# A change to a kernel

A Trainium2 kernel in Tile. Each change is traced through the code before it is run; then its result is given, and at the end why.

## The inputs

From the reference program:

~~~python
D_MODEL = 1024
BATCH = 1
SEQ = 1024
DEPTH = 2
HEAD_DIM = 64
GRID_W = 64
NA_HEADS = 4
SW_HEADS = 6
SW_KV_HEADS = 2
AX_HEADS = 6
AX_KV_HEADS = 2
MIX_WIDTH = (NA_HEADS + SW_HEADS + AX_HEADS) * HEAD_DIM
NA_WIN_ROWS = 8
NA_WIN_COLS = 16
SW_RADIUS = 128
BLOCK = 128
T5_BUCKETS = 32
T5_MAX_DIST = 128
ROPE_THETA = 10000.0
FFN_HIDDEN = ((8 * D_MODEL + 3 * 256 - 1) // (3 * 256)) * 256
IN_SPLITS = (NA_HEADS * HEAD_DIM, NA_HEADS * HEAD_DIM, NA_HEADS * HEAD_DIM,
             SW_HEADS * HEAD_DIM, SW_KV_HEADS * HEAD_DIM, SW_KV_HEADS * HEAD_DIM,
             AX_HEADS * HEAD_DIM, AX_KV_HEADS * HEAD_DIM, AX_KV_HEADS * HEAD_DIM)
IN_WIDTH = sum(IN_SPLITS)
GROUP_WIDTHS = (NA_HEADS * HEAD_DIM, SW_HEADS * HEAD_DIM, AX_HEADS * HEAD_DIM)
EPS = 1e-6
NEG_INF = -1e30
kernel_name = "hybrid_parallel_heads_encoder"
_drawn_inputs = setup_inputs
def setup_inputs(seed: int = 0) -> dict:
    key = jax.random.key(seed)
    ks = jax.random.split(key, 18)
    D = D_MODEL
    L = DEPTH
    F = FFN_HIDDEN
    def nrm(k, shape, scale):
        return jax.random.normal(k, shape, jnp.float32) * scale
    return {
        "x": nrm(ks[0], (BATCH, SEQ, D), 1.0),
        "c": nrm(ks[1], (BATCH, D), 1.0),
        "w_mod": nrm(ks[2], (L, D, 6 * D), 0.5 * D ** -0.5),
        "b_mod": nrm(ks[3], (L, 6 * D), 0.01),
        "g_attn": 1.0 + nrm(ks[4], (L, D), 0.01),
        "w_in": nrm(ks[5], (L, D, IN_WIDTH), D ** -0.5),
        "rpb_na": nrm(ks[6], (L, NA_HEADS, 2 * NA_WIN_ROWS - 1, 2 * NA_WIN_COLS - 1), 0.1),
        "sink_sw": nrm(ks[7], (L, SW_HEADS), 0.5),
        "t5_table": nrm(ks[8], (T5_BUCKETS, SW_HEADS), 0.1),
        "gq_ax": 1.0 + nrm(ks[9], (L, HEAD_DIM), 0.01),
        "gk_ax": 1.0 + nrm(ks[10], (L, HEAD_DIM), 0.01),
        "g_group": 1.0 + nrm(ks[11], (L, MIX_WIDTH), 0.01),
        "w_o": nrm(ks[12], (L, MIX_WIDTH, D), MIX_WIDTH ** -0.5),
        "g_ffn": 1.0 + nrm(ks[13], (L, D), 0.01),
        "w_gu": nrm(ks[14], (L, D, 2 * F), D ** -0.5),
        "w_down": nrm(ks[15], (L, F, D), F ** -0.5),
        "g_final": 1.0 + nrm(ks[16], (D,), 0.01),
    }
def setup_inputs(seed=0):
    import zlib
    import numpy as np
    out = dict(_drawn_inputs(seed))
    spreads = {}
    factors = {'g_attn': 8.0,
     'rpb_na': 6.647,
     'sink_sw': 8.0,
     't5_table': 7.348,
     'gq_ax': 8.0,
     'gk_ax': 8.0,
     'g_group': 8.0,
     'g_ffn': 8.0,
     'g_final': 5.791}
    for name, (base, spread) in spreads.items():
        noise = np.random.default_rng([zlib.crc32(name.encode()), seed]).standard_normal(out[name].shape)
        drawn = base * np.exp(spread * noise) if base else spread * noise
        out[name] = __import__('jax').numpy.asarray(drawn.astype(out[name].dtype))
    for name, factor in factors.items():
        out[name] = (out[name] * factor).astype(out[name].dtype)
    return out
~~~

## The kernel

This version passes the check below. Parts that the changes do not touch are left out, as marked.

~~~python
from contextlib import ExitStack
import numpy as np
import concourse.bass as bass
from concourse import mybir
from concourse._compat import with_exitstack
from concourse.masks import make_identity
F32 = mybir.dt.float32
F32R = mybir.dt.float32r
AF = mybir.ActivationFunctionType
ALU = mybir.AluOpType
AX = mybir.AxisListType
PSUM = bass.MemoryType.PSUM
DRAM = bass.MemoryType.DRAM
P = 128
D = 1024
S = 1024
KC = D // P
H = 512
FF = 2816
NF = FF // P
EPS = 1e-6
# ... lines 22 to 29 stand in the diff
    return ap.to_broadcast(shape)
# ... lines 31 to 37 stand in the diff
            kw["space"] = space
            if space == PSUM:
                kw.pop("side")
        cm = tc.tile_pool(**kw)
        p = cm.__enter__()
        return cm, p
    def close(cm):
        cm.__exit__(None, None, None)
    cp = ctx.enter_context(tc.tile_pool(name="const", bufs=1))
    wp = ctx.enter_context(tc.tile_pool(name="weights", bufs=1))
    dp = ctx.enter_context(tc.tile_pool(name="dram", bufs=1, space=DRAM))
    ident = cp.tile([P, P], F32, name="ident")
# ... lines 50 to 52 left out
    ones = cp.tile([P, 1], F32, name="ones")
    dve.memset(ones, 1.0)
    epst = cp.tile([P, 1], F32, name="epst")
    dve.memset(epst, EPS)
    condT = cp.tile([P, KC], F32, name="condT")
# ... lines 58 to 61 left out
    xd = dp.tile([P, KC, S], F32, name="xd")
    qkd = dp.tile([8, 2, 2, 64, S], F32, name="qkd")
    zAd = dp.tile([4, P, 23, 64], F32, name="zAd")
    skA = [dp.tile([64, 1860], F32, name=f"skA{l}") for l in range(2)]
    skB = dp.tile([6, P, 512], F32, name="skB")
    biasB = dp.tile([6, P, 384], F32, name="biasB")
    def stage():
        return wp.tile([P, 1024], F32, name="wst", tag="wst", bufs=2)
    def parts(t, a):
        return t if a == 1 else t.rearrange("p (a b) -> p a b", a=a)
    def split_tile(st, a=1, hl=None, eng=None):
        pl, tag, bufs = hl or (wp, "whl", 8)
        hi = pl.tile([P, 1024], F32R, name="whi", tag=tag, bufs=bufs)
        lo = pl.tile([P, 1024], F32R, name="wlo", tag=tag, bufs=bufs)
        act.copy(hi, st)
        (eng or pool).tensor_tensor(out=lo, in0=st, in1=f32(hi), op=ALU.subtract)
        return parts(hi, a), parts(lo, a)
    def split_w(src, a=1, hl=None, eng=None):
        st = stage()
        for dst, s in src(parts(st, a)):
            sp.dma_start(dst, s)
        return split_tile(st, a, hl, eng)
    def w_in_src(l, cols, kp):
        def src(v):
            rows = A["w_in"][l, 2 * kp * P : (2 * kp + 2) * P, :]
            rows = rows.rearrange("(k p) n -> p k n", p=P)
            o = 0
            for a, b in cols:
                yield v[:, :, o : o + b - a], rows[:, :, a:b]
                o += b - a
        return src
    C_COLS = [(1408, 1920)]
    V_COLS = [(512, 768), (1280, 1408), (1920, 2048)]
# ... lines 95 to 98 left out
    def w_rows(w, r0, hl=None):
        return split_w(lambda v: [(v, w[r0 : r0 + P, :])], 1, hl)
    def mm3(ps, ah, al, bh, bl, first, last):
        pe.matmul(ps, ah, bh, start=first, stop=False)
        pe.matmul(ps, al, bh, start=False, stop=False)
        pe.matmul(ps, ah, bl, start=False, stop=last)
    def mod_finish(l, g, ps, cols=slice(0, 8)):
# ... lines 106 to 117 left out
    def mod_step(l, g, k, acc, shared):
        st = (
            wp.tile([P, 1024], F32, name="wmt", tag="whl", bufs=8) if shared else stage()
        )
        sp.dma_start(st, A["w_mod"][l, k * P : (k + 1) * P, g * 1024 : (g + 1) * 1024])
        ck = condT[:, k : k + 1]
        if k == 0:
            dve.tensor_scalar(out=acc, in0=st, scalar1=ck, scalar2=None, op0=ALU.mult)
        else:
            dve.scalar_tensor_tensor(
                out=acc, in0=st, scalar=ck, in1=acc, op0=ALU.mult, op1=ALU.add
            )
    def mod_columns(l, g, acc, psp, tag="mm"):
        ps = psp.tile([P, 512], F32, name="ps_mod", tag=tag)
        for n in range(8):
            pe.matmul(
                ps[:, n : n + 1], acc[:, n * P : (n + 1) * P], ones, start=True, stop=True
            )
        mod_finish(l, g, ps[:, 0:8])
    def acc_tile():
        return cp.tile([P, 1024], F32, name="acc", tag="acc")
    todo = [(0, g) for g in (2, 3, 4, 5)] + [(1, g) for g in range(6)]
    going = [0, None]
    def mod_next(psp, shared=False):
        if not todo:
            return
        l, g = todo[0]
        k = going[0]
        if k == 0:
            going[1] = cp.tile([P, 1024], F32, name="acc", tag="acc")
        mod_step(l, g, k, going[1], shared)
        going[0] += 1
        if k == KC - 1:
            mod_columns(l, g, going[1], psp)
            todo.pop(0)
            going[0] = 0
    def square_sum(ntp, xt, half, eng=None):
        ssq = ntp.tile([P, H], F32, name="ssq", tag="ssq", bufs=2)
        c = slice(half * H, (half + 1) * H)
        for n in range(KC):
            if n == 0:
                act.activation(ssq, xt[:, n, c], AF.Square)
                continue
            sq = ntp.tile([P, H], F32, name="sq", tag="sq", bufs=2)
            act.activation(sq, xt[:, n, c], AF.Square)
            (eng or dve).tensor_tensor(out=ssq, in0=ssq, in1=sq, op=ALU.add)
        return ssq
    def rstd_cols(ssqs, width, nt, sp_, psp, tag="mm"):
        ps = psp.tile([P, 512], F32, name="ps_st", tag=tag)
        for j in range(nt):
            for i, s in enumerate(ssqs):
                pe.matmul(
                    ps[:, j : j + 1],
                    s[:, j * P : (j + 1) * P],
                    ones,
                    start=(i == 0),
                    stop=(i == len(ssqs) - 1),
                )
        r = sp_.tile([P, 8], F32, name="rstd", tag="rstd", bufs=2)
        act.activation(r[:, :nt], ps[:, :nt], AF.Sqrt, bias=epst, scale=1.0 / width)
        dve.reciprocal(r[:, :nt], r[:, :nt])
        return r
    def spread(r, j0, psp, tag="mm"):
        ps = psp.tile([P, 512], F32, name="ps_r", tag=tag)
        for j in range(4):
            pe.transpose(
                ps[:, j * P : (j + 1) * P], bc(r[:, j0 + j : j0 + j + 1], [P, P]), ident
            )
        return ps
    def h_chunk(ntp, rows, xt, half, n, l, o, sh0, hh, hl, on_pool):
        c = slice(half * H, (half + 1) * H)
        t = ntp.tile([P, H], F32, name="nt", tag="nt", bufs=3)
        sh = mods[l][:, sh0 + n : sh0 + n + 1]
        dve.scalar_tensor_tensor(
            out=t, in0=xt[:, n, c], scalar=gsc[l][:, o + n : o + n + 1], in1=rows,
            op0=ALU.mult, op1=ALU.mult,
        )
        act.activation(hh[:, n, c], t, AF.Identity, bias=sh)
        if on_pool:
            pool.tensor_scalar(
                out=t, in0=t, scalar1=1.0, scalar2=sh, op0=ALU.mult, op1=ALU.add
            )
            pool.tensor_tensor(out=hl[:, n, c], in0=t, in1=f32(hh[:, n, c]), op=ALU.subtract)
        else:
            dve.scalar_tensor_tensor(
                out=hl[:, n, c], in0=t, scalar=sh, in1=f32(hh[:, n, c]),
                op0=ALU.add, op1=ALU.subtract,
            )
    def norm_h(ntp, psp, xt, half, l, o, sh0, hh, hl):
        ssq = square_sum(ntp, xt, half)
        rows = spread(rstd_cols([ssq], D, 4, ntp, psp), 0, psp)
        for n in range(KC):
            h_chunk(ntp, rows, xt, half, n, l, o, sh0, hh, hl, n % 2)
    ps_cm, psl = open_pool("ps0", bufs=8, space=PSUM)
    x_cm, xp = open_pool("x", side="left")
    xt = xp.tile([P, KC, S], F32, name="xt")
    h_cm, hp = open_pool("h", side="right")
# ... lines 215 to 293 stand in the diff
            mm3(
# ... lines 295 to 306 stand in the diff
        sp.dma_start(
            skA[l], bc(A["rpb_na"][l].rearrange("h i d -> (h i d)")[None, :], [64, 1860])
        )
    close(st_cm)
    for l in range(2):
        last_layer = l == 1
# ... lines 313 to 341 stand in the diff
            ts_ = slice(t * P, (t + 1) * P)
            ps = psl.tile([P, 512], F32, name="ps_c", tag="mm")
            for k in range(KC):
# ... lines 345 to 361 stand in the diff
                out=q,
                in0=ps.rearrange("p (h d) -> p h d", h=8),
                in1=bc(r8[:, :, None], [P, 8, 64]),
# ... lines 365 to 372 stand in the diff
            q5 = q.rearrange("p h (a b f) -> p h a b f", a=2, b=2)
            t5_ = t2.rearrange("p h (a b f) -> p h a b f", a=2, b=2)
            s4 = cst[:, 1, :].rearrange("p (a b f) -> p a b f", a=2, b=2)
            for b in range(2):
                pool.tensor_tensor(
                    out=t5_[:, :, :, b, :],
                    in0=q5[:, :, :, 1 - b, :],
# ... lines 380 to 398 stand in the diff
            for g in range(2):
                pq = psl.tile([P, 4, P], F32R, name="pq", tag="mm")
                for i in range(4):
# ... lines 402 to 419 stand in the diff
            for k in range(KC):
                wh, wl = wV[k // 2]
                mm3(ps, hh[:, k, ts_], hl[:, k, ts_], wh[:, k % 2], wl[:, k % 2], k == 0, k == 7)
            return ps
        def v_split(t, ps):
            p3 = ps.rearrange("p (h d) -> p h d", h=8)
            act.copy(vs[:, t, :, 0:64], p3)
# ... lines 427 to 438 stand in the diff
            oneh = ct.tile([32, 512], F32R, name="oneh")
# ... lines 440 to 487 stand in the diff
                    z[hf * 64 : hf * 64 + 64],
                    bass.AP(
                        tensor=skA[l].tensor,
                        offset=skA[l].offset + 15 + h * 465 + 31 * (1 - hf),
                        ap=[[1859, 64], [31, 14], [1, 64]],
                    ),
                )
# ... lines 495 to 509 stand in the diff
                    mm3(ps, wh[:, k], wl[:, k], hh[:, k, c], hl[:, k, c], k == 0, k == 7)
                o = ab.tile([P, 2, H], F32, name="qko", tag="qko", bufs=2)
                ob = ab.tile([P, H], F32R, name="qkh", tag="qkh", bufs=2)
                act.activation(o[:, 0, :], ps, AF.Copy, scale=-0.125 if isq else 1.0)
                act.activation(ob, ps, AF.Copy, scale=-0.125 if isq else 1.0)
                dve.tensor_tensor(
                    out=o[:, 1, :], in0=o[:, 0, :], in1=f32(ob), op=ALU.subtract
                )
                if l == 0:
                    mod_next(psl, shared=True)
                for j in range(2):
                    sp.dma_start(
                        qkd[oc, j, :, :, c].rearrange("z p t -> p z t"),
                        o[j * 64 : j * 64 + 64],
                    )
        close(ab_cm)
        close(h_cm)
        close(ps_cm)
        y_cm, yp = open_pool("y", side="right")
        y = yp.tile([P, 8, S], F32, name="y")
        at_cm, atp = open_pool("att", side="right")
        psS_cm, psS = open_pool("psS", bufs=2, space=PSUM)
        psT_cm, psT = open_pool("psT", bufs=PS_T, space=PSUM)
        psV_cm, psV = open_pool("psV", bufs=4 - PS_T, space=PSUM)
        edge = [
            atp.tile([P, 2, 2, 256], F32R, name="edge", tag="edge", bufs=2) for _ in range(2)
# ... lines 536 to 564 left out
        class Pair:
            def __init__(self, row, vh, p):
                self.row, self.vh, self.p = row, vh, p
                self.rs = rs_tile()
# ... lines 569 to 585 left out
            def combine(self):
                r0 = (self.row % 2) * 64
                o0 = 64 - r0
                half = self.p // 2
                t = atp.tile([P, H], F32, name="cmb", tag="cmb", bufs=1)
                act.copy(t[r0 : r0 + 64], self.pvt[o0 : o0 + 64])
                dve.tensor_tensor(
                    out=y[r0 : r0 + 64, self.row // 2, half * H : (half + 1) * H],
                    in0=self.pvt[r0 : r0 + 64],
                    in1=t[r0 : r0 + 64],
                    op=ALU.add,
                )
        open_pv = [None]
# ... lines 599 to 606 stand in the diff
                j = 2 * self.p + c
                s = psS.tile([P, 1024], F32, name="sC", tag="S")
                for kb in range(2):
                    ks = slice(kb * 512, (kb + 1) * 512)
# ... lines 611 to 624 left out
            def turn(self, c):
# ... lines 626 to 628 left out
                for kb in range(2):
                    T = t_tile()
                    for i in range(4):
                        kc = kb * 4 + i
                        pe.transpose(T[:, i, :], self.pr[c][:, kc * P : (kc + 1) * P], ident)
                    split_pt(T, self.pt[kb][0][:, :, cc], self.pt[kb][1][:, :, cc])
            def pv(self, part):
                self.products(
                    [
                        (kb * 4 + i, self.pt[kb][0][:, i, :], self.pt[kb][1][:, i, :])
                        for kb in range(2)
                        for i in range(4)
# ... lines 641 to 661 stand in the diff
            def __init__(self, h, p, head):
                super().__init__(h, h, p)
                self.hd = head
                self.inner = p in (1, 2)
                self.pr = [None, None]
            def qk(self, c):
                rs, z, j = self.rs, self.hd.z, 2 * self.p + c
                s = psS.tile([P, 2, 512], F32, name="sA", tag="S")
                pr = self.pr[c] = pr_tile()
                if self.inner:
                    k0 = P * (j - 2)
                    parts = [(s[:, 0, :288], k0, 288), (s[:, 1, :288], k0 + 288, 288)]
# ... lines 674 to 679 left out
                else:
                    parts = [(s[:, 0, :], 0 if self.p == 0 else 512, 512)]
# ... lines 682 to 695 left out
                act.activation(
                    pw, pw, AF.Exp, bias=rs[:, c : c + 1], scale=-1.0,
                    accum_out=rs[:, 2 + c : 3 + c],
# ... lines 699 to 701 left out
            def turn(self, c):
# ... lines 703 to 712 left out
                if c and self.inner:
# ... lines 714 to 716 left out
                    pe.transpose(T[:, 1, :], self.pr[1][:, 512:640], ident)
# ... lines 718 to 720 left out
            def pv(self, part):
                k0 = {0: 0, 1: 1, 2: 3, 3: 4}[self.p]
                movs = [(k0 + i, self.pt[0][:, i, :], self.pt[1][:, i, :]) for i in range(4)]
                if self.inner:
                    e = self.e
                    movs.append((k0 - 1, e[:, 0, 0, :], e[:, 1, 0, :]))
                    movs.append((k0 + 4, e[:, 0, 1, :], e[:, 1, 1, :]))
# ... lines 728 to 735 stand in the diff
                sp.dma_start(self.z, biasB[h])
        class PairB(Pair):
            def __init__(self, h, p, group, head):
                super().__init__(4 + h, 4 + h // 3, p)
                self.gr, self.hd, self.h = group, head, h
                self.left, self.right = p > 0, p < 3
            def qk(self, c):
# ... lines 743 to 764 left out
                act.activation(
                    pr[:, c, a : b + 1], pr[:, c, a : b + 1], AF.Exp, bias=rs[:, c : c + 1],
                    scale=-1.0, accum_out=rs[:, 2 + c : 3 + c],
# ... lines 768 to 807 left out
        def norm_sum(chunks, ss, last):
            n = chunks[last]
            for half in range(2):
# ... lines 811 to 814 left out
                sq = atp.tile([P, H], F32, name="gsq", tag="cmb", bufs=1)
                act.activation(sq, y[:, n, c], AF.Square)
                pool.tensor_tensor(out=ss[:, c], in0=ss[:, c], in1=sq, op=ALU.add)
        def norm_scale(chunks, r):
            for half in range(2):
                c = slice(half * H, (half + 1) * H)
                ps = spread(r, 4 * half, psT, tag="T")
                rb = atp.tile([P, H], F32, name="rb", tag="rb", bufs=2)
# ... lines 823 to 827 left out
        for h in range(6):
            for p in range(4):
                stream.append((lambda h=h, p=p: PairC(h, p), None))
        for h in range(4):
            for p in range(4):
                stream.append((lambda h=h, p=p: PairA(h, p, heads["A", h]), None))
        for h in range(6):
            for p in range(4):
                stream.append(
                    (lambda h=h, p=p: PairB(h, p, heads["G", h // 3], heads["B", h]), None)
                )
# ... lines 839 to 847 stand in the diff
        norms = {
            23: ((5, 6, 7), 384.0), 39: ((0, 1), 256.0), 63: ((2, 3, 4), 384.0),
# ... lines 850 to 888 left out
        ps_cm, psl = open_pool("ps1", bufs=8, space=PSUM)
        x_cm, xp = open_pool("x", side="left")
        xt = xp.tile([P, KC, S], F32, name="xt")
# ... lines 892 to 896 left out
        for half, pl in ((0, y0p), (1, y1p)):
            yhl.append([pl.tile([P, 8, H], F32R, name=f"yhl{half}{i}") for i in range(2)])
        korder = (5, 6, 7, 0, 1, 2, 3, 4)
        for half in range(2):
            c = slice(half * H, (half + 1) * H)
            for k in korder:
                g = vec[:, 64 + k : 65 + k]
                act.activation(yhl[half][0][:, k, :], y[:, k, c], AF.Copy, scale=g)
                dve.scalar_tensor_tensor(
                    out=yhl[half][1][:, k, :], in0=y[:, k, c], scalar=g,
                    in1=f32(yhl[half][0][:, k, :]), op0=ALU.mult, op1=ALU.subtract,
                )
        def residual(ps, n, c, g0):
            dve.scalar_tensor_tensor(
                out=xt[:, n, c], in0=ps, scalar=mod[:, g0 + n : g0 + n + 1], in1=xt[:, n, c],
                op0=ALU.mult, op1=ALU.add,
            )
        pss = [psl.tile([P, 512], F32, name="ps_o", tag="mm") for _ in range(8)]
        for ki, k in enumerate(korder):
            wh, wl = w_rows(w_o, k * P)
            if l == 0:
                mod_next(psl, shared=True)
            for n in range(KC):
                ns = slice(n * P, (n + 1) * P)
                mm3(
                    pss[n], wh[:, ns], wl[:, ns], yhl[0][0][:, k, :], yhl[0][1][:, k, :],
                    ki == 0, ki == 7,
                )
        for n in range(KC):
            residual(pss[n], n, slice(0, H), 16)
        close(y0_cm)
        close(y_cm)
        h_cm, hp = open_pool("h2", side="right")
        hh = hp.tile([P, KC, S], F32R, name="hh2")
        hl = hp.tile([P, KC, S], F32R, name="hl2")
        nt_cm, ntp = open_pool("nt", side="right")
        for n in range(KC):
            wh, wl = w_cols(w_o, n * P)
            ps = psl.tile([P, 512], F32, name="ps_o", tag="mm")
            for ki, k in enumerate(korder):
                mm3(ps, wh[:, k], wl[:, k], yhl[1][0][:, k, :], yhl[1][1][:, k, :], ki == 0, ki == 7)
            residual(ps, n, slice(H, S), 16)
        for half in range(2):
# ... lines 940 to 956 left out
        def gu_block(b):
# ... lines 958 to 967 left out
            order = [(0, 0), (0, 1), (1, 0), (1, 1)]
            if b == 0:
                order = [(0, 0), (1, 0), (0, 1), (1, 1)]
# ... lines 971 to 973 left out
        def down(b, gs, ws, half):
            c = slice(half * H, (half + 1) * H)
            for n in range(KC):
                ns = slice(n * P, (n + 1) * P)
                ps = psl.tile([P, 512], F32, name="ps_d", tag="mm")
                for i in range(2):
                    mm3(
                        ps, ws[i][0][:, ns], ws[i][1][:, ns], gs[i][0][:, c], gs[i][1][:, c],
                        i == 0, i == 1,
                    )
                residual(ps, n, c, 40)
        NB = NF // 2
        prev = None
        for b in range(NB):
            gs = gu_block(b)
            if prev is not None and b < NB - 1:
                ws = []
                for i in range(2):
                    ws.append(w_rows(w_down, (2 * prev[0] + i) * P, (ffp, "wd", 4)))
                    mod_next(psl)
                for half in range(2):
                    down(*prev, ws, half)
            elif prev is not None:
# ... lines 997 to 1003 left out
        for half in range(2):
# ... lines 1005 to 1007 left out
        if not last_layer:
            h_cm, hp = open_pool("h", side="right")
            hh = hp.tile([P, KC, S], F32R, name="hh")
            hl = hp.tile([P, KC, S], F32R, name="hl")
# ... lines 1012 to 1018 left out
    for half in range(2):
        ssq = square_sum(ntp, xt, half)
# ... lines 1021 to 1078 left out
def kernel(**inputs):
# ... lines 1080 to 1083 left out
    arrays, A, C = {}, {}, {}
# ... lines 1085 to 1087 left out
        A[name] = nc.dram_tensor(
            f"in_{name}_dram", a.shape, mybir.dt.from_np(a.dtype), kind="ExternalInput"
        ).ap()
    for name, a in _constants().items():
        arrays[f"const_{name}_dram"] = a
        C[name] = nc.dram_tensor(
# ... lines 1094 to 1100 left out
~~~

## The check

Each version is built for the chip and then run in the instruction-level simulator with its race detector on. The run must end, and the outputs must be finite and agree with the reference within bounds. A version can fail by a data race, a semaphore race, a deadlock, NaN or inf, wrong values, a read of memory that it has not written, or a refusal by the build. The simulator fills memory that was never written with NaN and refuses most reads of bytes that still belong to an earlier tile. Tile gives a tile its slot at its first write; tiles of one tag take their slots in the order in which the code first writes them, while other ready work may be reordered; a deadlock over slots is found when the kernel is built.

## Change 1, to the kernel above

~~~diff
--- before.py
+++ after.py
@@ -22,8 +22,14 @@
 MASKED = 1e30
 BIG = 3.0e38
 PS_T = 3
-class Ctx:
-    pass
+class InOrder:
+    def __init__(self, tc, engine):
+        self.tc, self.engine = tc, engine
+    def __getattr__(self, name):
+        op = getattr(self.engine, name)
+        def issue(*args, **kwargs):
+            return self.tc.keep_in_program_order(op(*args, **kwargs))
+        return issue
 def f32(ap):
     return ap.bitcast(F32)
 def bc(ap, shape):
@@ -31,7 +37,9 @@
 @with_exitstack
 def trunk(ctx: ExitStack, tc, A, C, out, dbg=None):
     nc = tc.nc
-    pe, act, dve, pool, sp = nc.tensor, nc.scalar, nc.vector, nc.gpsimd, nc.sync
+    pe, act, dve, pool, sp = (
+        InOrder(tc, e) for e in (nc.tensor, nc.scalar, nc.vector, nc.gpsimd, nc.sync)
+    )
     def open_pool(name, bufs=1, side="left", space=None):
         kw = dict(name=name, bufs=bufs, side=side, reuse_waits="tile")
         if space is not None:
@@ -215,79 +223,112 @@
     hh = hp.tile([P, KC, S], F32R, name="hh")
     hl = hp.tile([P, KC, S], F32R, name="hl")
     st_cm, stp = open_pool("start", side="right")
-    c8 = stp.tile([KC, P], F32, name="c8")
-    sp.dma_start(c8, A["c"][0].rearrange("(k p) -> k p", p=P))
-    act.activation(c8, c8, AF.Silu)
-    pst = psl.tile([P, 512], F32, name="pst", tag="mm")
-    pe.transpose(pst[:, :KC], c8, ident[:KC, :KC])
-    dve.tensor_copy(condT, pst[:, :KC])
-    for l in range(2):
+    s2_cm, stp2 = open_pool("start2", side="left")
+    def x_load(half):
+        xn = []
+        for j in range(4):
+            t = stp.tile([P, D], F32, name="xn", tag="xn", bufs=4)
+            r0 = half * H + j * P
+            sp.dma_start(t, A["x"][0, r0 : r0 + P, :])
+            xn.append(t)
+        return xn
+    def x_rms(half, xn):
+        r = stp2.tile([P, 4], F32, name="rx", tag="rx", bufs=2)
+        for j in range(4):
+            junk = stp.tile([P, D], F32, name="junk", tag="junk", bufs=1)
+            act.activation(junk, xn[j], AF.Square, accum_out=r[:, j : j + 1])
+        act.activation(r, r, AF.Sqrt, bias=epst, scale=1.0 / D)
+        dve.reciprocal(r, r)
+        ps = spread(r, 0, psl)
+        rb = stp2.tile([P, H], F32, name="rb", tag="rb", bufs=2)
+        act.copy(rb, ps)
+        return rb
+    def x_turn(half, xn, ns):
+        c = slice(half * H, (half + 1) * H)
+        for n in ns:
+            ps = psl.tile([P, 512], F32, name="ps_x", tag="mm")
+            for i in range(4):
+                pe.transpose(
+                    ps[:, i * P : (i + 1) * P], xn[i][:, n * P : (n + 1) * P], ident
+                )
+            if n % 2:
+                act.copy(xt[:, n, c], ps)
+            else:
+                dve.tensor_copy(xt[:, n, c], ps)
+    def load_vecs(l):
         v = stp.tile([72, P], F32, name="v72", tag="v72", bufs=2)
-        sp.dma_start(v[0:48], A["b_mod"][l].rearrange("(k p) -> k p", p=P))
-        sp.dma_start(v[48:56], A["g_attn"][l].rearrange("(k p) -> k p", p=P))
-        sp.dma_start(v[56:64], A["g_ffn"][l].rearrange("(k p) -> k p", p=P))
-        sp.dma_start(v[64:72], A["g_group"][l].rearrange("(k p) -> k p", p=P))
+        pool.dma_start(v[0:48], A["b_mod"][l].rearrange("(k p) -> k p", p=P))
+        pool.dma_start(v[48:56], A["g_attn"][l].rearrange("(k p) -> k p", p=P))
+        pool.dma_start(v[56:64], A["g_ffn"][l].rearrange("(k p) -> k p", p=P))
+        pool.dma_start(v[64:72], A["g_group"][l].rearrange("(k p) -> k p", p=P))
+        return v
+    def turn_vecs(l, v):
         pst = psl.tile([P, 512], F32, name="pst", tag="mm")
         pe.transpose(pst[:, :72], v, ident[:72, :72])
         dve.tensor_copy(vecs[l], pst[:, :72])
-    def x_load(half):
-        xn = []
-        for j in range(2):
-            t = stp.tile([P, 2, D], F32, name="xn", tag="xn", bufs=3)
-            r0 = half * H + j * 2 * P
-            sp.dma_start(t, A["x"][0, r0 : r0 + 2 * P, :].rearrange("(i p) d -> p i d", p=P))
-            xn.append(t)
-        return xn
-    def x_turn(half, xn):
-        for n in range(KC):
-            ps = psl.tile([P, 512], F32, name="ps_x", tag="mm")
-            for i in range(4):
-                pe.transpose(
-                    ps[:, i * P : (i + 1) * P], xn[i // 2][:, i % 2, n * P : (n + 1) * P], ident
-                )
-            if n % 2 and half == 0:
-                dve.tensor_copy(xt[:, n, half * H : (half + 1) * H], ps)
-            else:
-                act.copy(xt[:, n, half * H : (half + 1) * H], ps)
-        return square_sum(stp, xt, half, pool if half else dve)
-    def x_rows(ssq):
-        ps = spread(rstd_cols([ssq], D, 4, stp, psl), 0, psl)
-        rb = stp.tile([P, H], F32, name="rb", tag="rb", bufs=2)
-        act.copy(rb, ps)
-        return rb
-    rows = [x_rows(x_turn(0, x_load(0))), None]
-    T0 = 4
-    pssC = [psl.tile([P, 512], F32, name="ps_c", tag="mm") for _ in range(T0)]
-    wC = []
-    for n in range(KC):
-        gm = stp.tile([P, KC, 2, P], F32, name="gm", tag="gm", bufs=2)
+    def gm_load(n):
+        gm = stp.tile([P, KC, 2, P], F32, name="gm", tag="gm", bufs=3)
         for g in range(2):
             c0 = g * 1024 + n * P
             sp.dma_start(
                 gm[:, :, g, :], A["w_mod"][0, :, c0 : c0 + P].rearrange("(k p) n -> p k n", p=P)
             )
-        if n % 2 == 0:
-            wC.append(split_w(w_in_src(0, C_COLS, n // 2), 2))
-        if n == 3:
-            xn1 = x_load(1)
+        return gm
+    def gemv_block(n, gm):
         ga = stp.tile([P, 2 * P], F32, name="ga", tag="ga", bufs=2)
+        gb = stp.tile([P, 3, 2 * P], F32, name="gb", tag="gb", bufs=1)
         for k in range(KC):
             src = gm[:, k, :, :].rearrange("p g n -> p (g n)")
             ck = condT[:, k : k + 1]
             if k == 0:
                 dve.tensor_scalar(out=ga, in0=src, scalar1=ck, scalar2=None, op0=ALU.mult)
-            else:
+            elif k < 5:
                 dve.scalar_tensor_tensor(
                     out=ga, in0=src, scalar=ck, in1=ga, op0=ALU.mult, op1=ALU.add
                 )
+            else:
+                act.activation(gb[:, k - 5, :], src, AF.Copy, scale=ck)
+                if k > 5:
+                    pool.tensor_tensor(
+                        out=gb[:, 0, :], in0=gb[:, 0, :], in1=gb[:, k - 5, :], op=ALU.add
+                    )
         ps = psl.tile([P, 512], F32, name="ps_mod", tag="mm")
         for g in range(2):
-            pe.matmul(
-                ps[:, g : g + 1], ga[:, g * P : (g + 1) * P], ones, start=True, stop=True
-            )
+            for i, t in enumerate((ga, gb[:, 0, :])):
+                pe.matmul(
+                    ps[:, g : g + 1], t[:, g * P : (g + 1) * P], ones,
+                    start=(i == 0), stop=(i == 1),
+                )
         for g in range(2):
             mod_finish(0, g, ps[:, g : g + 1], slice(n, n + 1))
-        h_chunk(stp, rows[0], xt, 0, n, 0, 0, 0, hh, hl, True)
+    c8 = stp.tile([KC, P], F32, name="c8")
+    sp.dma_start(c8, A["c"][0].rearrange("(k p) -> k p", p=P))
+    xn0 = x_load(0)
+    v0 = load_vecs(0)
+    act.activation(c8, c8, AF.Silu)
+    gms = {0: gm_load(0)}
+    wC = [split_w(w_in_src(0, C_COLS, 0), 2)]
+    gms[1] = gm_load(1)
+    pst = psl.tile([P, 512], F32, name="pst", tag="mm")
+    pe.transpose(pst[:, :KC], c8, ident[:KC, :KC])
+    dve.tensor_copy(condT, pst[:, :KC])
+    x_turn(0, xn0, range(KC))
+    rows = [x_rms(0, xn0), None]
+    turn_vecs(0, v0)
+    gms[2] = gm_load(2)
+    gemv_block(0, gms.pop(0))
+    T0 = 4
+    pssC = [psl.tile([P, 512], F32, name="ps_c", tag="mm") for _ in range(T0)]
+    for n in range(KC):
+        if n % 2 == 0 and n < 6:
+            wC.append(split_w(w_in_src(0, C_COLS, n // 2 + 1), 2))
+        if n + 3 < KC:
+            gms[n + 3] = gm_load(n + 3)
+        if n == 4:
+            xn1 = x_load(1)
+        if n + 1 < KC:
+            gemv_block(n + 1, gms.pop(n + 1))
+        h_chunk(stp2, rows[0], xt, 0, n, 0, 0, 0, hh, hl, n % 2)
         wh, wl = wC[n // 2]
         for t in range(T0):
             ts_ = slice(t * P, (t + 1) * P)
@@ -295,12 +336,19 @@
                 pssC[t], hh[:, n, ts_], hl[:, n, ts_], wh[:, n % 2], wl[:, n % 2],
                 n == 0, n == KC - 1,
             )
+        if n == 4:
+            v1 = load_vecs(1)
         if n == 5:
-            ssq1 = x_turn(1, xn1)
-        if n == 7:
-            rows[1] = x_rows(ssq1)
+            x_turn(1, xn1, range(0, 4))
+        if n == 6:
+            x_turn(1, xn1, range(4, KC))
+            turn_vecs(1, v1)
+            rows[1] = x_rms(1, xn1)
     for n in range(KC):
-        h_chunk(stp, rows[1], xt, 1, n, 0, 0, 0, hh, hl, n % 2)
+        sp.dma_start(xd[:, n, 0:H], xt[:, n, 0:H])
+    for n in range(KC):
+        h_chunk(stp2, rows[1], xt, 1, n, 0, 0, 0, hh, hl, n % 2)
+    close(s2_cm)
     sp.dma_start(sinkc, bc(A["sink_sw"].rearrange("l h -> (l h)")[None, :], [P, 12]))
     dve.tensor_scalar(out=sinkc, in0=sinkc, scalar1=-1.0, scalar2=None, op0=ALU.mult)
     for l in range(2):
@@ -313,29 +361,24 @@
         w_in, w_o, w_gu, w_down = A["w_in"][l], A["w_o"][l], A["w_gu"][l], A["w_down"][l]
         mod, vec = mods[l], vecs[l]
         for n in range(KC):
-            sp.dma_start(xd[:, n, :], xt[:, n, :])
+            if l:
+                sp.dma_start(xd[:, n, :], xt[:, n, :])
+            else:
+                sp.dma_start(xd[:, n, H:S], xt[:, n, H:S])
         close(x_cm)
         qk_cm, qkp = open_pool("qk", side="left")
         ct_cm, ct = open_pool("ct", side="left")
         def qk_tile():
-            return qkp.tile([P, S], F32R, name="qk", tag="qk", bufs=10)
-        qkC = [[qk_tile() for _ in range(5)] for _ in range(2)]
+            return qkp.tile([P, 5, S], F32R, name="qk", tag="qk", bufs=2)
+        qkC = [qk_tile() for _ in range(2)]
+        sx = [ct.tile([P, 1024], F32, name="sx", tag="sx", bufs=4) for _ in range(4)]
         g8 = ct.tile([P, 8, 64], F32, name="g8")
         sp.dma_start(g8[:, 0:6, :], bc(A["gq_ax"][l][None, None, :], [P, 6, 64]))
         sp.dma_start(g8[:, 6:8, :], bc(A["gk_ax"][l][None, None, :], [P, 2, 64]))
-        pool.tensor_scalar(
-            out=g8[:, 0:6, :], in0=g8[:, 0:6, :], scalar1=0.125, scalar2=1.0,
-            op0=ALU.mult, op1=ALU.mult,
-        )
+        act.activation(g8[:, 0:6, :], g8[:, 0:6, :], AF.Copy, scale=0.125)
         if l:
             pssC = []
             wC = [split_w(w_in_src(l, C_COLS, kp), 2) for kp in range(4)]
-        sx = []
-        for kp in range(4):
-            st = ct.tile([P, 1024], F32, name="sx", tag="sx", bufs=4)
-            for dst, v in w_in_src(l, V_COLS, kp)(parts(st, 2)):
-                sp.dma_start(dst, v)
-            sx.append(st)
         def c_proj(t):
             if t < len(pssC):
                 return pssC[t]
@@ -345,17 +388,18 @@
                 wh, wl = wC[k // 2]
                 mm3(ps, hh[:, k, ts_], hl[:, k, ts_], wh[:, k % 2], wl[:, k % 2], k == 0, k == 7)
             return ps
-        def c_rope(t, ps):
+        def c_norm(t, ps):
             ts_ = slice(t * P, (t + 1) * P)
             cst = ct.tile([P, 2, 64], F32, name="cst", tag="cst", bufs=2)
             sp.dma_start(cst, C["rope"][ts_])
-            sq = ct.tile([P, 512], F32, name="csq", tag="t1", bufs=6)
+            sq = ct.tile([P, 512], F32, name="csq", tag="t1", bufs=5)
             act.activation(sq, ps, AF.Square)
             r8 = ct.tile([P, 8], F32, name="r8", tag="r8", bufs=2)
             dve.tensor_reduce(
                 out=r8, in_=sq.rearrange("p (h d) -> p h d", h=8), axis=AX.X, op=ALU.add
             )
             act.activation(r8, r8, AF.Sqrt, bias=epst, scale=1.0 / 64)
+            yield
             dve.reciprocal(r8, r8)
             q = ct.tile([P, 8, 64], F32, name="cq", tag="cq", bufs=2)
             dve.tensor_tensor(
@@ -365,8 +409,8 @@
                 op=ALU.mult,
             )
             dve.tensor_tensor(out=q, in0=q, in1=g8, op=ALU.mult)
-            t1 = ct.tile([P, 8, 64], F32, name="ct1", tag="t1", bufs=6)
-            t2 = ct.tile([P, 8, 64], F32, name="ct2", tag="t1", bufs=6)
+            t1 = ct.tile([P, 8, 64], F32, name="ct1", tag="t1", bufs=5)
+            t2 = ct.tile([P, 8, 64], F32, name="ct2", tag="t1", bufs=5)
             pool.tensor_tensor(
                 out=t1, in0=q, in1=bc(cst[:, 0:1, :], [P, 8, 64]), op=ALU.mult
             )
@@ -380,19 +424,19 @@
                     in1=bc(s4[:, None, :, b, :], [P, 8, 2, 16]),
                     op=ALU.mult,
                 )
-            dve.tensor_tensor(out=t1, in0=t1, in1=t2, op=ALU.add)
+            yield t1, t2
+        def c_split(t1):
             qn = ct.tile([P, 2, 5, 2, 64], F32R, name="qn", tag="qn", bufs=3)
-            for g in range(2):
-                tq = t1[:, 3 * g : 3 * g + 3, :]
-                tk = bc(t1[:, 6 + g : 7 + g, :], [P, 2, 64])
-                act.copy(qn[:, g, 0:3, 0, :], tq)
-                dve.tensor_tensor(
-                    out=qn[:, g, 0:3, 1, :], in0=tq, in1=f32(qn[:, g, 0:3, 0, :]), op=ALU.subtract
-                )
-                act.copy(qn[:, g, 3, :, :], tk)
-                dve.tensor_tensor(
-                    out=qn[:, g, 4, :, :], in0=tk, in1=f32(qn[:, g, 3, :, :]), op=ALU.subtract
-                )
+            tq = t1[:, 0:6, :].rearrange("p (g h) d -> p g h d", g=2)
+            tk = bc(t1[:, 6:8, None, :], [P, 2, 2, 64])
+            act.copy(qn[:, :, 0:3, 0, :], tq)
+            act.copy(qn[:, :, 3, :, :], tk)
+            dve.tensor_tensor(
+                out=qn[:, :, 0:3, 1, :], in0=tq, in1=f32(qn[:, :, 0:3, 0, :]), op=ALU.subtract
+            )
+            dve.tensor_tensor(
+                out=qn[:, :, 4, :, :], in0=tk, in1=f32(qn[:, :, 3, :, :]), op=ALU.subtract
+            )
             return qn
         def c_turn(t, qn):
             ts_ = slice(t * P, (t + 1) * P)
@@ -402,18 +446,17 @@
                     pe.transpose(
                         pq[:, i, :], qn[:, g, i, :, :].rearrange("p a d -> p (a d)"), identr
                     )
-                for i in range(4):
-                    if i % 2:
-                        act.copy(qkC[g][i][:, ts_], f32(pq[:, i, :]))
-                    else:
-                        dve.tensor_copy(qkC[g][i][:, ts_], f32(pq[:, i, :]))
+                if g:
+                    act.copy(qkC[g][:, 0:4, ts_], f32(pq))
+                else:
+                    dve.tensor_copy(qkC[g][:, 0:4, ts_], f32(pq))
             pk = psl.tile([P, 2, P], F32R, name="pk", tag="mm")
             for g in range(2):
                 pe.transpose(
                     pk[:, g, :], qn[:, g, 4, :, :].rearrange("p a d -> p (a d)"), identr
                 )
-            act.copy(qkC[0][4][:, ts_], f32(pk[:, 0, :]))
-            dve.tensor_copy(qkC[1][4][:, ts_], f32(pk[:, 1, :]))
+            act.copy(qkC[0][:, 4, ts_], f32(pk[:, 0, :]))
+            dve.tensor_copy(qkC[1][:, 4, ts_], f32(pk[:, 1, :]))
         def v_proj(t):
             ts_ = slice(t * P, (t + 1) * P)
             ps = psl.tile([P, 512], F32, name="ps_v", tag="mm")
@@ -427,12 +470,9 @@
             dve.tensor_tensor(
                 out=vs[:, t, :, 64:128], in0=p3, in1=f32(vs[:, t, :, 0:64]), op=ALU.subtract
             )
-        qns = {}
-        for t in range(8):
-            ps = c_proj(t)
-            if t > 1:
-                c_turn(t - 2, qns.pop(t - 2))
-            qns[t] = c_rope(t, ps)
+        for kp in range(4):
+            for dst, v in w_in_src(l, V_COLS, kp)(parts(sx[kp], 2)):
+                sp.dma_start(dst, v)
         if l == 0:
             t5 = ct.tile([32, 6], F32, name="t5")
             sp.dma_start(t5, A["t5_table"])
@@ -440,48 +480,71 @@
             pool.dma_start(oneh, C["onehot"])
             mB = ct.tile([P, 384], F32, name="mB")
             sp.dma_start(mB, C["maskB"])
-            for h in range(6):
-                t5b = ct.tile([32, P], F32, name="t5b", tag="t5b", bufs=2)
-                t5h = ct.tile([32, 2, P], F32R, name="t5h", tag="t5h", bufs=2)
-                pool.tensor_copy(t5b, bc(t5[:, h : h + 1], [32, P]))
-                pool.tensor_copy(t5h[:, 0, :], t5b)
-                pool.tensor_tensor(
-                    out=t5h[:, 1, :], in0=t5b, in1=f32(t5h[:, 0, :]), op=ALU.subtract
-                )
-                ps = psl.tile([P, 512], F32, name="ps_b", tag="mm")
-                for i in range(2):
-                    pe.matmul(ps, t5h[:, i, :], oneh, start=(i == 0), stop=(i == 1))
-                u = ct.tile([P, 512], F32, name="u", tag="t1", bufs=6)
-                act.copy(u, ps)
-                sp.dma_start(skB[h], u)
-                b = ct.tile([P, 384], F32, name="bB", tag="t1", bufs=6)
-                sp.dma_start(
-                    b,
-                    bass.AP(
-                        tensor=skB.tensor, offset=skB[h].offset + 127, ap=[[511, P], [1, 384]]
-                    ),
-                )
-                pool.tensor_tensor(out=b, in0=mB, in1=b, op=ALU.subtract)
-                sp.dma_start(biasB[h], b)
-        wV = [split_tile(sx[kp], 2, eng=(dve if kp % 2 else pool)) for kp in range(4)]
+            t5h = ct.tile([32, 2, 6], F32R, name="t5h")
+            dve.tensor_copy(t5h[:, 0, :], t5)
+            dve.tensor_tensor(out=t5h[:, 1, :], in0=t5, in1=f32(t5h[:, 0, :]), op=ALU.subtract)
+        def bias_row(h):
+            ps = psl.tile([P, 512], F32, name="ps_b", tag="mm")
+            for i in range(2):
+                pe.matmul(
+                    ps, bc(t5h[:, i, h : h + 1], [32, P]), oneh, start=(i == 0), stop=(i == 1)
+                )
+            u = ct.tile([P, 512], F32, name="u", tag="bB", bufs=2)
+            act.copy(u, ps)
+            sp.dma_start(skB[h], u)
+        def bias_table(h):
+            b = ct.tile([P, 384], F32, name="bB", tag="bB", bufs=2)
+            sp.dma_start(
+                b,
+                bass.AP(
+                    tensor=skB.tensor, offset=skB[h].offset + 127, ap=[[511, P], [1, 384]]
+                ),
+            )
+            pool.tensor_tensor(out=b, in0=mB, in1=b, op=ALU.subtract)
+            sp.dma_start(biasB[h], b)
+        def split_wV():
+            return [split_tile(sx[kp], 2, eng=(dve if kp % 2 else pool)) for kp in range(4)]
+        ahead = 6 if l == 0 else 0
+        psc = {t: c_proj(t) for t in range(ahead)}
+        qts, qns = {}, {}
+        early = []
+        for t in range(9):
+            if t + ahead < 8:
+                psc[t + ahead] = c_proj(t + ahead)
+            if t < 8:
+                norm = c_norm(t, psc.pop(t))
+                next(norm)
+            if l == 0 and 3 <= t <= 6:
+                early.append(v_proj(t - 3))
+            if t < 8:
+                qts[t] = next(norm)
+            if t > 0:
+                t1, t2 = qts.pop(t - 1)
+                dve.tensor_tensor(out=t1, in0=t1, in1=t2, op=ALU.add)
+                qns[t - 1] = c_split(t1)
+            if t > 1:
+                c_turn(t - 2, qns.pop(t - 2))
+            if t + ahead == 7:
+                wV = split_wV()
+            if l == 0:
+                if 1 <= t <= 6:
+                    bias_row(t - 1)
+                if 2 <= t <= 7:
+                    bias_table(t - 2)
+        while len(early) < 2:
+            early.append(v_proj(len(early)))
+        c_turn(7, qns.pop(7))
+        if l == 0:
+            early.append(v_proj(4))
+        close(ct_cm)
+        vs_cm, vsp = open_pool("vs", side="left")
+        vs = vsp.tile([P, 8, 8, P], F32R, name="vs")
         for t in range(8):
-            if t < 2:
-                c_turn(6 + t, qns.pop(6 + t))
-            if t == 2:
-                close(ct_cm)
-                vs_cm, vsp = open_pool("vs", side="left")
-                vs = vsp.tile([P, 8, 8, P], F32R, name="vs")
-                for i, ps in enumerate(early):
-                    v_split(i, ps)
-            ps = v_proj(t)
-            if t < 2:
-                early = [ps] if t == 0 else early + [ps]
-            else:
-                v_split(t, ps)
+            v_split(t, early[t] if t < len(early) else v_proj(t))
         ab_cm, ab = open_pool("ab", side="left")
         mA = ab.tile([P, 64], F32, name="mA")
         sp.dma_start(mA, C["maskA"])
-        for h in range(4):
+        def z_load(h):
             z = ab.tile([P, 14, 64], F32, name="zt", tag="zt", bufs=2)
             for hf in range(2):
                 sp.dma_start(
@@ -495,15 +558,25 @@
             pool.tensor_tensor(
                 out=z, in0=bc(mA[:, None, :], [P, 14, 64]), in1=z, op=ALU.subtract
             )
+            return z
+        def z_store(h, z):
             sp.dma_start(zAd[h, :, 0:14, :], z)
             pool.memset(z[64:128, 2, :], MASKED)
             pool.memset(z[0:64, 10, :], MASKED)
+            return z
+        def z_inner(h, z):
             sp.dma_start(zAd[h, :, 14:23, :], z[:, 2:11, :])
         for oc in range(8):
             c0 = oc * P if oc < 4 else 768 + (oc - 4) * P
             isq = oc in (0, 1, 4, 5, 6)
             wh, wl = w_cols(w_in, c0)
+            if oc < 4:
+                z = z_load(oc)
+            if 1 <= oc < 5:
+                z_inner(oc - 1, zp)
             for half in range(2):
+                if oc < 4 and half:
+                    zp = z_store(oc, z)
                 c = slice(half * H, (half + 1) * H)
                 ps = psl.tile([P, 512], F32, name="ps_ab", tag="mm")
                 for k in range(KC):
@@ -599,8 +672,9 @@
         class PairC(Pair):
             def __init__(self, h, p):
                 super().__init__(10 + h, 6 + h // 3, p)
-                self.q = qkC[h // 3][h % 3]
-                self.k = qkC[h // 3][3:]
+                g = qkC[h // 3]
+                self.q = g[:, h % 3, :]
+                self.k = [g[:, 3, :], g[:, 4, :]]
                 self.pr = [None, None]
             def qk(self, c):
                 rs = self.rs
@@ -641,21 +715,18 @@
                     ],
                     part,
                 )
-        def load_q(oc, j):
-            dst = qk_tile()
+        def load_q(dst, oc, j):
             pool.dma_start(dst, qkd[oc, j].rearrange("z p t -> (z p) t"))
             return dst
-        def load_k(oc, j):
-            res = []
+        def load_k(t, oc, j):
             for z in range(2):
-                dst = qk_tile()
-                pool.dma_start(dst, bc(qkd[oc, j, z : z + 1], [2, 64, S]))
-                res.append(dst)
-            return res
+                pool.dma_start(t[:, z, :], bc(qkd[oc, j, z : z + 1], [2, 64, S]))
+            return [t[:, 0, :], t[:, 1, :]]
         class HeadA:
             def __init__(self, h):
-                self.k = load_k(2 + h // 2, h % 2)
-                self.q = load_q(h // 2, h % 2)
+                t = qk_tile()
+                self.k = load_k(t, 2 + h // 2, h % 2)
+                self.q = load_q(t[:, 2, :], h // 2, h % 2)
                 self.z = atp.tile([P, 23, 64], F32, name="zA", tag="zA", bufs=2)
                 sp.dma_start(self.z, zAd[h])
         class PairA(Pair):
@@ -728,8 +799,12 @@
                 self.products(movs, part)
         class GroupB:
             def __init__(self, g):
-                self.k = load_k(7, g)
-                self.q = [load_q(4 + h // 2, h % 2) for h in range(3 * g, 3 * g + 3)]
+                t = qk_tile()
+                self.k = load_k(t, 7, g)
+                self.q = [
+                    load_q(t[:, 2 + h % 3, :], 4 + h // 2, h % 2)
+                    for h in range(3 * g, 3 * g + 3)
+                ]
         class HeadB:
             def __init__(self, h):
                 self.z = atp.tile([P, 384], F32, name="bz", tag="bz", bufs=2)
@@ -839,9 +914,9 @@
         preload = {}
         def at(n, key, make):
             preload.setdefault(n, []).append((key, make))
-        for n, h in ((14, 0), (18, 1), (25, 2), (29, 3)):
+        for n, h in ((14, 0), (25, 1), (29, 2), (33, 3)):
             at(n, ("A", h), lambda h=h: HeadA(h))
-        for n, g in ((36, 0), (42, 1)):
+        for n, g in ((37, 0), (41, 1)):
             at(n, ("G", g), lambda g=g: GroupB(g))
         for h in range(6):
             at(40 + 4 * h - 4, ("B", h), lambda h=h: HeadB(h))
~~~

### Trace

1. Inventory, in diff order.
 - `Ctx` becomes `InOrder`; all five engine handles are wrapped.
 - Start phase: pools `start` (right) and `start2` (left); tags `xn` 4, `junk` 1, `gm` 3, `ga` 2, `gb` 1, `rx`, `rb`, `nt`; vector loads move to the Pool queue; row statistics come from `xn`; `xd` is stored in halves.
 - Layer head: ten `qk` tiles become two of [P,5,S]; `t1` 6→5; `c_norm` becomes a generator; `c_split` is merged over groups, and `c_turn` copies slots 0:4 of a group at once.
 - Bias: `bias_row`/`bias_table`, tag `bB` 2, broadcast stationary.
 - `ahead`, `early`, `wV` order; z work interleaved.
 - `PairC`, `HeadA` and `GroupB` index the big tiles; preload moves to 14, 25, 29, 33, 37, 41.

2. `InOrder`. Each call returns `self.tc.keep_in_program_order(op(...))`, so the instruction is still traced by Tile. Could a fixed order close a cycle? Data dependencies point backward in program order, so a cycle needs a slot whose release is issued after the waiting write and depends on it. The steps below count slots that way. The method's body is not printed, so nothing is inferred from it.

3. Start space. New `start`: c8 0.5, xn 16, junk 4, v72 1, gm 24, ga 2, gb 3 = 50.5 KiB. New `start2`: nt 6, rb 4, rx tiny = about 10. Sum about 60.5. Old: c8 0.5, v72 1, xn 24, ssq and sq 8, rb 4, gm 16, ga 2, nt 6 = 61.5 and a small rstd. It shrinks. `s2_cm` closes before `x_cm`, the tile stack below it on the left.

4. Row statistics. `xn[j]` holds 128 tokens by 1024 features; `AF.Square` with `accum_out=r[:, j : j + 1]` sums a token's row into column j. Then `bias=epst, scale=1.0 / D`, reciprocal, and `spread(r, 0, psl)` reads columns 0..3, all written. The result is a row over 512 tokens in `rb`, as the old `x_rows` gave. Second half: `x_load(1)` at n=4 needs four `xn` slots; their readers, `x_turn(0)` and `x_rms(0)`, are issued before the loop. `x_turn(1)` runs chunks 0..3 at n=5 and 4..7 at n=6, before `rows[1]` is consumed. Closed.

5. GEMV. Are gms present and slots free? 0, 1, 2 load up front; `gemv_block(0)` precedes the loop. n=0 loads 3 into gm0's slot, then runs block 1; n=4 loads 7; n=6 runs block 7. k=0..4 sum in `ga`; k=5,6,7 land in `gb[:, 0..2]`, Pool adding 1 and 2 into 0. All eight terms occur once. Matmuls per g: i=0 starts, i=1 stops, and g=0 is finished before g=1 starts. The Trainium skill (PSUM) says a starting matmul clears the bank's bits but not its data, so column 0 survives. `turn_vecs(0, v0)` precedes the first `mod_finish`; `turn_vecs(1, v1)` at n=6 precedes layer 1 modulation. `h_chunk(n)` follows `gemv_block(n)` in every trip.

6. Start PSUM and weights. `pssC` holds four of eight banks; the turns and gemv rotate in the others. `wC[n // 2]`: entry 0 is made before the loop, 1 at n=0, 2 at n=2, 3 at n=4, each before its use at n=2, 4, 6. Eight `whl` tiles are then full.

7. `wV` takes those same eight slots. Does any reader of `wC` come later? Layer 0: `ahead` is 6, c_proj(6) at t=0 and c_proj(7) at t=1; `split_wV()` is at t=1, after it. Layer 1: both at t=7, in that order. First `v_proj` is t=3, or after the loop. Closed.

8. Layer 0 banks. Six C banks before the loop; c_proj(6) makes 7, norm 0 releases one: 6. t=1: 7, then 6. t=2: 5, with `pq`, `pk` and `ps_b` in the free three. t=3: v_proj makes 6, norm 3 releases to 5. t=6: one C and four V, 5. t=7: four V. After v_proj(4): five, split after `vs` opens. No trip needs a ninth bank.

9. Tag `t1` at 5: at trip t, t1 and t2 of t-1 are live, plus at most csq, ct1, ct2 of t: five at most. The pair of t-1 is released by `c_split` after. `qn` holds at most two of three. `bB`: u0; then u1, b0 at t=2; b0 takes u0's slot once `skB[0]` is stored, an earlier SP instruction; u2 takes u1's. No cycle.

10. Do the merged indices keep the meaning? `"p (g h) d -> p g h d"` gives heads 3g..3g+2; keys 6+g are doubled into slots 3 (high) and 4 (low). `c_turn` writes `qkC[g][:, 0:4, ts_]` and `[:, 4, ts_]`; `PairC` reads `h % 3`, 3, 4. All written for all eight t, with `c_turn(7)` after the loop.

11. Bias stationary. `t5h` [32,2,6] is written by DVE high then low; `bc(t5h[:, i, h : h + 1], [32, P])` gives the values the old `t5h` [32,2,P] held. The weight step of 0 lies inside the range that the Trainium skill (TensorE) lists for fast weight load. `spread` already feeds the PE a zero-step operand, though in fp32.

12. z work: z_load(1) takes the second `zt` slot before `z_inner(0, zp)`; z_inner(1) uses the `zp` set in trip 1; oc=4 drains the fourth. The memsets follow the read by the first store, and Tile tracks that order.

13. `xd`: halves 0:H and H:S are both stored before `close(x_cm)`; xt is not changed between.

14. Preload slots. C group 0 ends with pair 11, A0 at 14. Group 1 ends at 23, A1 at 25. A0 ends at 27, A2 at 29; A1 at 31, A3 at 33; A2 at 35, G0 at 37; A3 at 39, G1 at 41. Each comes two or more after the slot's last pair and before its own first pair (24, 28, 32, 36, 40, 52). Could a Pool DMA wait on a pv issued later that needs Pool? The stream driver is left out. The old preload at 25 already needed group 1 key tiles, released by pair 23: the same distance of two, though there the scheduler was free to reorder. Not shown to fail.

15. Weighing. No data, slot or index fault follows from the printed lines. The riskiest access is the Pool-queue load into a `qk` slot at 25 under fixed order; the pair distance of two closes it as far as printed. The forecast is a pass, with a slot deadlock as the main remaining doubt.

Verdict before the run: it passes the check (chance of passing: 76 in 100).

### Result

The version deadlocked.

~~~text
DeadlockException: Deadlock detected!
Tile ps_mod_6051 (needed by I-6052, InstMatmult from kernel.py::31) is waiting for a slot of tag 'mm' of pool 'ps1' (bufs=8); all of that tag's slots are held by ps_o_5802, ps_o_5803, ps_o_5804, ps_o_5805, ps_o_5806, ps_o_5807, ps_o_5808, ps_o_5809.
If the tiles on a line above must be live at the same time, raise bufs= for their tag or give some of them another tag.
  line 1172, in kernel: with _tile.TileContext(nc) as tc:
~~~

## Trying a fix

Trace steps 6 and 8 counted banks only up to the early V tiles. The message concerns pool `ps1`: `ps_o_5802` to `ps_o_5809` are the eight `pss` tiles, all eight `mm` slots. `mod_next` runs sixteen times in the `oc` loop, then once per `ki`; its 24th call, at `ki == 7`, ends group (0, 4), and `mod_columns` asks for a ninth bank. The numbers agree: 33 per earlier trip, one `acc`, six for `w_rows` and three for the step lead from 5810 to `ps_mod_6051`. Without a fixed order the last `mm3` calls and `residual` could pass that matmul. `InOrder` likely forbids it, so the slot waits on later work. The call must follow a release: after `mm3` is too early, since `residual` frees the banks. Neither printed `mod_next` call elsewhere holds eight accumulators.

~~~diff
--- before.py
+++ after.py
@@ -990,5 +990,5 @@
         for ki, k in enumerate(korder):
             wh, wl = w_rows(w_o, k * P)
-            if l == 0:
+            if l == 0 and ki < KC - 1:
                 mod_next(psl, shared=True)
             for n in range(KC):
@@ -1000,4 +1000,6 @@
         for n in range(KC):
             residual(pss[n], n, slice(0, H), 16)
+        if l == 0:
+            mod_next(psl, shared=True)
         close(y0_cm)
         close(y_cm)
~~~

Seven modulation steps stay in the loop, and the eighth comes after every `residual`, so `ps_mod` takes a bank whose readers are all issued earlier. The number and order of `mod_next` calls stay the same, and group (0, 4) still ends before the second norm. No tile or pool grows. The main risk is another wait on later work, hidden until now, in the left-out `gu_block` or the last feed-forward block. A pass is more likely than not. Chance of passing: 75 in 100.

The patched version passed the check.

The pass confirms that the early bank request was the fault and that fixed order hides no further deadlock; the patched version was not run on a chip. The patch cures the fault and adds no ordering rule. "after every `residual`" is too wide: only the eight first-half ones precede the call. The patch also puts the eighth step's multiply behind those eight residuals in the Vector engine's code order, though only the columns had to move; the order of the loads on `sp` is unchanged.

## Why change 1 failed

A fixed order cannot hold a slot wait ahead of the work that frees the slot. The rule comes from the check's own terms: slots go at first writes, in code order, while other ready work may be reordered. The same lines stood in the first kernel, where `pe` was plain `nc.tensor`; that freedom let the scheduler place the finishing `mm3` calls and the residuals first.

On a chip. The build stops while the instructions are being ordered, so no program exists and nothing reaches a chip.

On a chip. The build stops while the instructions are being ordered, so no program exists and nothing reaches a chip.

The trace in hindsight. Step 2 stated the right test, a slot "whose release is issued after the waiting write and depends on it", then said "The steps below count slots that way". They counted only places the diff edits. `InOrder` wraps all five engine handles, so the unedited output projection was changed as well, and no step visited it.

Step 8 counted banks for layer 0's `ps0` loop only, and `ps1` was never counted. Step 15's "No data, slot or index fault follows from the printed lines" was therefore false.

The body of `keep_in_program_order` is not printed. That it fixes the order is read from its name, and the message and the pass of the patched version agree with that.

Step 15 kept a slot deadlock as the main doubt but attached it to the `qk` loads of step 14. The message does not name that place, and the patched version passes with those loads unchanged.

To carry over. When a change fixes program order on engines the scheduler was free to reorder, recount every pool tag in the whole kernel, unedited code included. Look for a write needing one more slot than `bufs` whose slots are freed only by work that the order puts behind that write, either later on its engine or on another engine that waits for such work.
